# A change to a kernel

A Trainium2 kernel in Tile for eight cores. Each change is traced through the code before it is run; then its result is given, and at the end why.

## The inputs

From the reference program:

~~~python
D_MODEL = 1024
BATCH = 1
SEQ = 256
DEPTH = 2
N_MIXERS = 2
HEAD_DIM = 64
MIX_WIDTH = D_MODEL
MEM_HEADS = 4
MEM_WIDTH = MEM_HEADS * HEAD_DIM
TOK_WIDTH = MIX_WIDTH - MEM_WIDTH
MEM_LEN = 256
S5_GROUP_CH = 16
S5_GROUPS = TOK_WIDTH // S5_GROUP_CH
S5_STATE = 64
DT_MIN = 0.001
DT_MAX = 0.1
MOBA_HEADS = TOK_WIDTH // HEAD_DIM
MOBA_BLOCK = 256
MOBA_TOPK = 3
Q_CHUNK = 32
FFN_HIDDEN = -(-(8 * D_MODEL) // (3 * 256)) * 256
N_S5_LAYERS = (DEPTH + 1) // 2
N_MOBA_LAYERS = DEPTH // 2
RMS_EPS = 1e-6
NEG_INF = -1e30
kernel_name = "hybrid_s5_moba_memory_trunk"
~~~

The reference program's inputs, by name, type and shape, before any split over the cores:

~~~text
x: bfloat16 [1, 256, 1024]
mem: bfloat16 [1, 256, 1024]
mem_norm_g: bfloat16 [1024]
w_mem_kv: bfloat16 [1024, 512]
mix_norm_g: bfloat16 [2, 1024]
s5_w_in: bfloat16 [1, 1024, 1024]
s5_lambda_re: bfloat16 [1, 48, 64]
s5_lambda_im: bfloat16 [1, 48, 64]
s5_log_dt: bfloat16 [1, 48]
s5_b_re: bfloat16 [1, 48, 64, 16]
s5_b_im: bfloat16 [1, 48, 64, 16]
s5_c_re: bfloat16 [1, 48, 16, 64]
s5_c_im: bfloat16 [1, 48, 16, 64]
s5_d: bfloat16 [1, 768]
s5_w_glu: bfloat16 [1, 768, 768]
s5_b_glu: bfloat16 [1, 768]
moba_w_in: bfloat16 [1, 1024, 2560]
w_out: bfloat16 [2, 1024, 1024]
ffn_norm_g: bfloat16 [2, 1024]
w_gate: bfloat16 [2, 1024, 2816]
w_up: bfloat16 [2, 1024, 2816]
w_down: bfloat16 [2, 2816, 1024]
final_norm_g: bfloat16 [1024]
~~~

## The kernel

This version passes the check below. Parts that the changes do not touch are left out, as marked.

~~~python
import numpy as np
import concourse.bass as bass
import concourse.tile as tile
from concourse import mybir
from concourse.masks import make_identity
BF = mybir.dt.bfloat16
F16 = mybir.dt.float16
F32 = mybir.dt.float32
ALU = mybir.AluOpType
ACTF = mybir.ActivationFunctionType
AX = mybir.AxisListType
ET = mybir.EngineType
ALL = ("core_a", "core_b", "hbm")
GROUPS = [list(range(8))]
EPS = 1e-6
MAGIC = 12582912.0
TWO_PI = 6.283185307179586
HT = ((0, 128), (128, 128), (256, 96))
def input_shard_spec():
    return {
        "mem": (None, ALL, None),
        "s5_lambda_re": (None, ALL, None),
# ... lines 23 to 34 left out
        "w_up": (None, None, ALL),
        "w_down": (None, ALL, None),
    }
def _core_table():
    slopes = 2.0 ** (-8.0 * (np.arange(12) + 1) / 12)
    t = np.zeros((8, 202), np.float32)
    for c in range(8):
        h0 = c + c // 2
        t[c, 0:2] = slopes[h0:h0 + 2]
        t[c, 2 + c] = 1.0
        na = 64 if c % 2 == 0 else 32
        t[c, 10:10 + na] = 1.0
        t[c, 106 + na:202] = 1.0
    return t
def _lane_table():
    p = np.arange(128)
    tok = 4 * (p % 32) + p // 32
    t = np.zeros((128, 32 + 128 + 256), np.float32)
    t[p, p % 16] = 1.0
    t[:, 32:160] = (p[:, None] % 32) == (p[None, :] % 32)
    d = tok[:, None] - tok[None, :]
    t[:, 160:288] = 128 + d
    t[:, 288:416] = np.where(d >= 0, d, 1e30)
    return t
def kernel(tc, ins, outs):
    nc = tc.nc
    V, A, P, T, S = nc.vector, nc.scalar, nc.gpsimd, nc.tensor, nc.sync
    out = outs[0]
    core_tab = nc.inline_tensor(_core_table(), name="core_tab")
    lane_tab = nc.inline_tensor(_lane_table(), name="lane_tab")
    x = ins["x"][0]
    mem = ins["mem"][0]
    def after(dma, ins_):
        if ins_ is not None:
            tc.add_manual_dep(dma.ins, ins_.ins.name, mybir.DependencyInfo(mybir.DependencyClass.Sync, mybir.DependencyReason.DATA), reason="load pacing")
        return dma
    with (
        tc.sbuf_pool(name="wts", bufs=1) as wp,
        tc.sbuf_pool(name="act", bufs=1) as sp,
        tc.sbuf_pool(name="rot", bufs=2) as rp,
        tc.psum_pool(name="ps", bufs=1) as pp,
    ):
        def sb(shape, dt, name):
            return sp.tile(shape, dt, name=name)
        def rot(shape, dt, tag, bufs=2):
            return rp.tile(shape, dt, name=tag, tag=tag, bufs=bufs)
        def ps_mm(shape, name, dt=F32):
            return pp.tile(shape, dt, name=name, tag="mm", bufs=4)
        def ps_tp(shape, name, dt=BF):
            return pp.tile(shape, dt, name=name, tag="tp", bufs=2)
        jk = pp.tile([128, 512], F32, name="jk", tag="jk", bufs=1)
        fill = wp.tile([128, 512], BF, name="fill")
        V.memset(fill[:], 0.0)
        def busy(n):
            for _ in range(n):
                T.matmul(jk[:], fill[:, 0:128], fill[:], start=True, stop=True)
        def ps_sm(shape, name, dt=F32):
            return pp.tile(shape, dt, name=name, tag="sm", bufs=1)
        def kcols(w, start, n):
            return w.rearrange("(k p) n -> p k n", p=128)[:, :, bass.ds(start, n)]
# ... lines 95 to 102 left out
        bglu = sb([96, 1], BF, "bglu")
        gfr = sb([4, 256], BF, "gfr")
        win = wp.tile([128, 8, 160], BF, name="win")
        wkv = wp.tile([128, 8, 96], BF, name="wkv")
        wglu = wp.tile([96, 8, 96], BF, name="wglu")
        wo = [wp.tile([128, 8, 128], BF, name=f"wo{l}") for l in range(2)]
        wgu = [wp.tile([128, 8, 2, 352], BF, name=f"wgu{l}") for l in range(2)]
        wd = [wp.tile([128, 3, 1024], BF, name=f"wd{l}") for l in range(2)]
        ctab = wp.tile([128, 202], F32, name="ctab")
        lane = wp.tile([128, 416], F32, name="lane")
        wmo = wp.tile([128, 8, 416], BF, name="wmo")
        gfin = wp.tile([128, 256], F32, name="gfin")
        S.dma_start(out=xm[32:64, :], in_=mem)
        A.dma_start(out=ldt[:], in_=ins["s5_log_dt"][0].rearrange("(a b) -> b a", b=2))
        A.dma_start(out=prow[0:3, :], in_=ins["s5_lambda_re"][0].rearrange("(a b) p -> a (b p)", b=2))
        A.dma_start(out=prow[3:6, :], in_=ins["s5_lambda_im"][0].rearrange("(a b) p -> a (b p)", b=2))
        A.dma_start(out=grow[0:16, :], in_=ins["mix_norm_g"].rearrange("l (k p) -> (l k) p", p=128))
        pid = nc.sync.partition_id()
        S.dma_start(out=xm[0:32, :], in_=x.rearrange("(h c j) n -> h j c n", h=2, j=4)[bass.ds(pid // 4, 1), bass.ds(pid % 4, 1)].rearrange("a b c n -> (a b c) n"))
        warm = sb([128, 1], F32, "warm")
        V.memset(warm[:], 0.0)
        A.activation(warm[:], warm[:], ACTF.Exp)
        for ri, sfx in enumerate(("re", "im")):
            S.dma_start(out=bc[:, ri], in_=ins["s5_b_" + sfx][0].rearrange("(a b) p c -> (b p) a c", b=2))
        S.dma_start(out=grow[16:24, :], in_=ins["mem_norm_g"].rearrange("(k p) -> k p", p=128))
        S.dma_start(out=grow[24:26, :], in_=ins["ffn_norm_g"][:, :])
        for ri, sfx in enumerate(("re", "im")):
            S.dma_start(out=cc[:, ri, 0, :], in_=ins["s5_c_" + sfx][0].rearrange("g c p -> (g c) p"))
        S.dma_start(out=d_t[:], in_=ins["s5_d"][0].rearrange("(a q) -> q a", a=3))
        S.dma_start(out=win[:, :, 0:96], in_=kcols(ins["s5_w_in"][0], pid * 96, 96))
        S.dma_start(out=ctab[:], in_=core_tab[bass.ds(pid, 1), :].to_broadcast([128, 202]))
        tail = []
        def paced(dep, out_, in_):
            d = S.dma_start(out=out_, in_=in_)
            after(d, dep)
            if len(tail) >= 6:
                after(d, tail[-6])
            tail.append(d)
        def load_mem(dep):
            paced(dep, win[:, :, 96:160], kcols(ins["s5_w_in"][0], (pid // 2) * 64 + 768, 64))
            paced(dep, wkv[:, :, 0:64], kcols(ins["w_mem_kv"], (pid // 2) * 64, 64))
            paced(dep, wkv[:, :, 64:96], kcols(ins["w_mem_kv"], pid * 32 + 256, 32))
            paced(dep, bglu[:], ins["s5_b_glu"].rearrange("o n -> n o"))
            paced(dep, wglu[:], ins["s5_w_glu"][0].rearrange("(k p) n -> p k n", p=96))
            for h in range(2):
                paced(dep, xo[:, h, :], x[128 * h:128 * h + 128, bass.ds(pid * 128, 128)].rearrange("(c j) n -> j c n", j=4))
        def load_wo(dep, l):
            paced(dep, wo[l][0:96, 0:4], ins["w_out"][l, 0:384].rearrange("(k p) n -> p k n", p=96))
            paced(dep, wo[l][0:96, 4:8], ins["w_out"][l, 384:768].rearrange("(k p) n -> p k n", p=96))
            paced(dep, wo[l][96:128], ins["w_out"][l, 768:1024].rearrange("(k p) n -> p k n", p=32))
        def load_gu(dep, l, i):
            for q in range(4):
                paced(dep, wgu[l][:, 2 * q:2 * q + 2, i, :], ins[("w_gate", "w_up")[i]][l].rearrange("(k p) n -> p k n", p=128)[:, 2 * q:2 * q + 2, :])
        def load_wd(dep, l):
            for j in range(2):
                paced(dep, wd[l][:, j, :], ins["w_down"][l, 128 * j:128 * j + 128, :])
            paced(dep, wd[l][0:96, 2, :], ins["w_down"][l, 256:352, :])
        def load_tabs(dep):
            paced(dep, lane[:], lane_tab[:, :])
            paced(dep, gfr[:], ins["final_norm_g"].rearrange("(q n) -> q n", q=4))
        mw = ins["moba_w_in"][0]
        def load_mo(dep):
            for o, n, st in ((0, 128, (pid + pid // 2) * 64), (128, 128, (pid + pid // 2) * 64 + 768),
                             (256, 96, pid * 96 + 1536), (352, 64, (pid // 2) * 64 + 2304)):
                for q in range(2):
                    paced(dep, wmo[:, 4 * q:4 * q + 4, o:o + n], kcols(mw, st, n)[:, 4 * q:4 * q + 4, :])
        ident = wp.tile([128, 128], BF, name="ident")
        make_identity(nc, ident[:])
        ntab = wp.tile([128, 73], F32, name="ntab")
# ... lines 172 to 174 left out
        gm = wp.tile([128, 2], F32, name="gm")
# ... lines 176 to 178 left out
        ones1 = wp.tile([128, 1], BF, name="ones1")
        V.memset(ones1[:], 1.0)
        mhalf = wp.tile([128, 2], F32, name="mhalf")
        V.memset(mhalf[:], -0.5)
        p1 = sb([128, 2, 3, 65], BF, "p1")
        p2 = sb([128, 2, 3, 65], BF, "p2")
        V.memset(p1[:, :, :, 0:1], 0.0)
        V.memset(p2[:, :, :, 0:1], 0.0)
        cfa = [sb([128, 3, 8, 32], BF, f"cfa{ri}") for ri in range(2)]
        for ri in range(2):
            V.memset(cfa[ri][:, :, 0:3, :], 0.0)
        sel2 = wp.tile([2, 128], BF, name="sel2")
        V.tensor_copy(sel2[:].rearrange("p (b q) -> p b q", b=2), ident[0:2, 0:2].unsqueeze(2).to_broadcast([2, 2, 64]))
        sel4 = wp.tile([4, 128], BF, name="sel4")
        V.tensor_copy(sel4[:].rearrange("p (b q) -> p b q", b=4), ident[0:4, 0:4].unsqueeze(2).to_broadcast([4, 4, 32]))
        identh = wp.tile([128, 128], F16, name="identh")
        V.tensor_copy(identh[:], ident[:])
        nident = wp.tile([128, 128], F16, name="nident")
        V.tensor_scalar_mul(nident[:], ident[:], -1.0)
        identf = wp.tile([128, 128], F32, name="identf")
        V.tensor_copy(identf[:], ident[:])
        rep32 = wp.tile([32, 4, 32], BF, name="rep32")
        V.tensor_copy(rep32[:], ident[0:32, 0:32].unsqueeze(1).to_broadcast([32, 4, 32]))
        ag_h = [sb([128, 8, 256], F16, f"ag_h{i}") for i in range(2)]
        ag_y = [sb([96, 8, 128], F16, f"ag_y{h}") for h in range(2)]
        ag_m = [[sb([128, 8, 128], F16, f"ag_m{l}{h}") for h in range(2)] for l in range(2)]
        ag_x = [[sb([128, 8, 128], F16, f"ag_x{l}{h}") for h in range(2)] for l in range(3)]
        ag_s = [[sb([128, 8, 1], F32, f"ag_s{l}{h}") for h in range(2)] for l in range(3)]
        rs_0 = [sb([128, 8, 128], F16, f"rs_0{h}") for h in range(2)]
        rs_1 = [sb([128, 1024], F16, f"rs_1{h}") for h in range(2)]
        ag_o = [sb([128, 8, 256], BF, f"ag_o{h}") for h in range(2)]
        recvs = ag_h + ag_y + ag_m[0] + ag_m[1] + ag_x[0] + ag_x[1] + ag_x[2] + ag_s[0] + ag_s[1] + ag_s[2] + rs_0 + rs_1 + ag_o
        with (
            tc.collective(replica_groups=GROUPS, shared_outs=[t[:] for t in recvs], sems=len(recvs)) as cc_,
            tc.manual_schedule(engines={ET.PE, ET.Activation, ET.DVE, ET.Pool}),
        ):
            sem_of = {id(t): s for t, s in zip(recvs, cc_.sems)}
            def gather(dst, src):
                s = sem_of[id(dst)]
                inc = cc_.remote_dma_broadcast_einops(dst[:], src, remote_sem=s, repeat="R p f -> S p R f")
                cc_.wait_inc(s, inc, acquire=[dst[:]])
            def alltoall(dst, src, pat, **kw):
                s = sem_of[id(dst)]
                inc = cc_.remote_dma_broadcast_einops(dst[:], src, remote_sem=s, rearrange=pat, **kw)
                cc_.wait_inc(s, inc, acquire=[dst[:]])
            def rstd_from(ss, r):
                t = rot([128, 1], F32, "rstd_t", 4)
                V.tensor_scalar(t[:], ss, 1.0 / 1024, EPS, ALU.mult, ALU.add)
                P.tensor_tensor(r, t[:], mhalf[:, 0:1], op=ALU.pow)
            rT = ps_sm([128, 6], "rT", BF)
            dps = ps_mm([128, 3], "dps")
            T.matmul(dps[:], sel2[:], ldt[:], start=True, stop=True)
            T.transpose(rT[:], prow[:], ident[0:6, 0:6])
            dt = sb([128, 3], F32, "dt")
            A.activation(dt[:], dps[:], ACTF.Exp)
            lam = sb([128, 2, 3], F32, "lam")
            V.tensor_copy(lam[:].rearrange("p a b -> p (a b)"), rT[:])
            ld = sb([128, 2, 3], F32, "ld")
            V.tensor_tensor(ld[:], lam[:], dt[:].unsqueeze(1).to_broadcast([128, 2, 3]), op=ALU.mult)
            ssx = sb([64, 1], F32, "ssx")
            junk = sb([64, 1024], BF, "junk")
            A.activation(junk[:], xm[:], ACTF.Square, accum_out=ssx[:])
            mag = sb([128, 3, 9], F32, "mag")
            V.tensor_tensor(mag[:], ld[:, 0, :].unsqueeze(2).to_broadcast([128, 3, 9]),
                            ntab[:, 0:9].unsqueeze(1).to_broadcast([128, 3, 9]), op=ALU.mult)
            A.activation(mag[:].rearrange("p a b -> p (a b)"), mag[:].rearrange("p a b -> p (a b)"), ACTF.Exp)
            thf = sb([128, 3], F32, "thf")
            V.tensor_scalar_mul(thf[:], ld[:, 1, :], 1.0 / TWO_PI)
            f2 = lambda t: t.rearrange("p a b c -> p (a b c)")
            def phase_steps(n0, n, nm):
                ph = sb([128, 2, 3, n], F32, nm)
                phr = sb([128, 2, 3, n], F32, nm + "_r")
                return ph, [
                    lambda: V.tensor_tensor(ph[:, 1], thf[:].unsqueeze(2).to_broadcast([128, 3, n]),
                                            ntab[:, n0:n0 + n].unsqueeze(1).to_broadcast([128, 3, n]), op=ALU.mult),
                    lambda: V.tensor_scalar_add(ph[:, 0], ph[:, 1], 0.25),
                    lambda: V.tensor_scalar(f2(phr[:]), f2(ph[:]), MAGIC, MAGIC, ALU.add, ALU.subtract),
                    lambda: V.tensor_tensor(f2(ph[:]), f2(ph[:]), f2(phr[:]), op=ALU.subtract),
                ]
# ... lines 258 to 294 left out
            def make_w1p(key):
                ar, br = pairs[key]
                w1p[key] = sb([128, 3, 4, 32], F16, "w1p_" + key)
                V.tensor_tensor(
                    w1p[key][:], pw[:, ar, :, 0:4].unsqueeze(3).to_broadcast([128, 3, 4, 32]),
                    bd[:, br].unsqueeze(2).to_broadcast([128, 3, 4, 32]), op=ALU.mult)
            V.tensor_copy(cc[:, :, 1, :], cc[:, :, 0, :])
            cps = ps_tp([128, 2, 96], "cps")
            for ri in range(2):
                T.transpose(cps[:, ri], cc[:, ri].rearrange("p d q -> p (d q)"), ident[0:96, 0:96])
            dcol_ps = ps_sm([128, 3], "dcol_ps")
            T.matmul(dcol_ps[:], rep32[:].rearrange("p a b -> p (a b)"), d_t[:], start=True, stop=True)
            busy(3)
            make_w1p("rr")
            dx = V.tensor_tensor(xT[0][:], tpx[:, :, 0:32], gx[:, 0:8].unsqueeze(2).to_broadcast([128, 8, 32]), op=ALU.mult)
            load_mem(dx)
            load_wo(dx, 0)
            load_tabs(dx)
            load_gu(dx, 0, 0)
            make_w1p("ii")
            cd = sb([128, 2, 3, 32], BF, "cd")
            V.tensor_tensor(cd[:].rearrange("p r a (g c) -> p (r a) g c", g=2),
                            cps[:].rearrange("p r (a g c) -> p (r a) g c", g=2, a=3),
                            gm[:].unsqueeze(1).unsqueeze(3).to_broadcast([128, 6, 2, 16]), op=ALU.mult)
            make_w1p("ri")
            make_w1p("ir")
# ... lines 321 to 348 left out
            def make_w1(ri):
                a, b, idn = (("rr", "ii", nident), ("ri", "ir", identh))[ri]
                wps = ps_mm([128, 3, 128], f"w1ps{ri}")
                for q in range(3):
                    T.matmul(wps[:, q], w1p[a][:, q].rearrange("p j c -> p (j c)"), identh[:], start=True, stop=False)
                    T.matmul(wps[:, q], w1p[b][:, q].rearrange("p j c -> p (j c)"), idn[:], start=False, stop=True)
                A.copy(w1[ri][:].rearrange("p a n -> p (a n)"), wps[:].rearrange("p a n -> p (a n)"))
# ... lines 356 to 359 left out
            def hx(i, k, a, b):
                return ag_h[i][:, a:b, 32 * k:32 * k + 32]
            U = sb([128, 3, 2, 32], F16, "U")
# ... lines 363 to 376 left out
            def make_cw(key, eng):
                qr, cr = {"ii": (1, 1), "rr": (0, 0), "ri": (0, 1), "ir": (1, 0)}[key]
                cw[key] = sb([128, 3, 5, 32], F32, "cw_" + key)
                eng.tensor_tensor(cw[key][:], (qn if qr == cr else qneg)[:, qr].unsqueeze(3).to_broadcast([128, 3, 5, 32]),
                                  cd[:, cr].unsqueeze(2).to_broadcast([128, 3, 5, 32]), op=ALU.mult)
# ... lines 382 to 441 left out
            def emit_y(h):
# ... lines 443 to 445 left out
                for i in range(4):
                    for si, st in enumerate(steps):
                        for q in range(3):
# ... lines 449 to 452 left out
                            else:
                                wi, src, part = st
                                T.matmul(o, cfa[wi][:, q, 4 + i, :], src[:, part, q, ks],
                                         start=False, stop=(si == 5), tile_position=(0, 32 * q))
                A.activation(y_own[h][:], y[0:96, :], ACTF.Gelu)
                gather(ag_y[h], y_own[h][:])
            emit_y(0)
            emit_y(1)
            def mem_scores(qm, tag):
                s = ps_mm([128, 256], "ms_" + tag)
                for i in range(2):
                    T.matmul(s[:, 128 * i:128 * i + 128], qm, km[:, 128 * i:128 * i + 128], start=True, stop=True)
                return s
            ms0 = [mem_scores(qm0[:, 128 * h:128 * h + 128], f"l0{h}") for h in range(2)]
            busy(1)
            exp_warm = sb([96, 1], F32, "exp_warm")
            A.activation(exp_warm[:], y_own[1][:, 0:1], ACTF.Exp, scale=0.0)
            place = sb([128, 8, 128], BF, "place")
            P.tensor_tensor(place[:], ident[:].unsqueeze(1).to_broadcast([128, 8, 128]), ctab[:, 2:10].unsqueeze(2).to_broadcast([128, 8, 128]), op=ALU.mult)
            def softmax_T(s_in, nk, bias, scale, tag, ev):
                pr = rot([128, 256], F16, "pr_" + tag)
                rs = rot([128, 1], F32, "rs_" + tag)
                A.activation(pr[:, 0:nk], s_in, ACTF.Exp, bias=bias, scale=scale, accum_out=rs[:])
                V.reciprocal(rs[:], rs[:])
                V.tensor_scalar_mul(pr[:, 0:nk], pr[:, 0:nk], rs[:])
                return pr
            def flip(pr, nk, tag, ev):
                n = nk // 128
                tp = ps_tp([128, 2, 128], "tp_" + tag, F16)
                for k in range(n):
                    T.transpose(tp[:, k, :], pr[:, 128 * k:128 * k + 128], identh[:])
                pT = rot([128, 2, 128], F16, "pT_" + tag)
                (A.copy if ev is A else ev.tensor_copy)(pT[:, 0:n].rearrange("p a q -> p (a q)"), tp[:, 0:n].rearrange("p a q -> p (a q)"))
                return pT
            def row_max(s):
                nmax = rot([128, 1], F32, "mmax")
                V.reduce_max(nmax[:], s[:], axis=AX.X, negate=True)
                return nmax
            mix = [[sb([128, 128], F16, f"mix{l}{h}") for h in range(2)] for l in range(2)]
            nmax0 = [row_max(ms0[h]) for h in range(2)]
            for h in range(2):
                z = ps_mm([96, 128], f"z{h}")
                for k in range(8):
                    d = T.matmul(z[:], wglu[:, k, :], ag_y[h][:, k, :], start=(k == 0), stop=(k == 7))
                if h == 1:
                    load_gu(d, 0, 1)
                prm = softmax_T(ms0[h][:], 256, nmax0[h][:], 1.0, "m", V)
                V.tensor_scalar_mul(yh[h][:], y_own[h][:], 0.5)
                th = rot([96, 128], F32, "th")
                A.activation(th[:], z[:], ACTF.Tanh, bias=bh[:], scale=0.5)
                pT = flip(prm, 256, "m", V)
                mo = ps_mm([128, 128], f"mo{h}")
                for k in range(2):
                    T.matmul(mo[96:128, :], vm[:, k, :], pT[:, k, :], start=(k == 0), stop=(k == 1), tile_position=(0, 96))
                d = V.scalar_tensor_tensor(mix[0][h][0:96, :], th[:], 1.0, yh[h][:], ALU.add, ALU.mult)
                A.copy(mix[0][h][96:128, :], mo[96:128, :])
                gather(ag_m[0][h], mix[0][h][:])
            load_wd(d, 0)
            busy(3)
            j8 = sb([128, 8], F32, "j8")
            V.tensor_tensor_reduce(j8[:], gx[:, 8:16], ctab[:, 2:10], 1.0, 0.0, ALU.mult, ALU.add, gx[:, 26:27])
            alibi = []
            for a in range(2):
                it = sb([128, 256], F32, f"alibi{a}")
                V.tensor_scalar(it[:], lane[:, 160:416], ctab[:, a:a + 1], -8.0, ALU.mult, ALU.mult)
                alibi.append(it)
            selb = sb([128, 32], F16, "selb")
            V.tensor_copy(selb[:], lane[:, 0:32])
            gps = ps_mm([128, 256], "gps")
            T.matmul(gps[:], sel4[:], gfr[:], start=True, stop=True)
            V.tensor_copy(gfin[:], gps[:])
            hi = [[sb([128, 128], F16, f"hi{l}{h}") for h in range(2)] for l in range(3)]
            def out_proj(l, h, terms):
                acc = ps_mm([128, 128], f"x1_{l}{h}")
                for i, (lhs, rhs) in enumerate(terms):
                    T.matmul(acc[:], lhs, rhs, start=(i == 0), stop=False)
                for k in range(8):
                    T.matmul(acc[:], wo[l][:, k, :], ag_m[l][h][:, k, :], start=False, stop=(k == 7))
                return acc
            def share_a(acc, g, dst):
                snd = rot([128, 128], F16, "snd", 4)
                A.mul(snd[:], acc[:], g)
                gather(dst, snd[:])
            def share_b(acc, l, h):
                sq = rot([128, 128], BF, "sq")
                A.activation(sq[:], acc[:], ACTF.Square)
                A.copy(hi[l][h][:], acc[:])
                ssp = ps_sm([128, 1], f"ssp{l}{h}")
                T.matmul(ssp[:], sq[:], ones1[:], start=True, stop=True)
                ssc = rot([128, 1], F32, "ssc", 4)
                V.tensor_copy(ssc[:], ssp[:])
                gather(ag_s[l][h], ssc[:])
            def share_x(acc, g, dst, l, h):
                share_a(acc, g, dst)
                share_b(acc, l, h)
            def xk(src, k):
                return src[:, k, :]
            def norm_of(src):
                ss = rot([128, 1], F32, "ss", 3)
                V.tensor_reduce(ss[:], src[:].rearrange("p r o -> p (r o)"), axis=AX.X, op=ALU.add)
                r = rot([128, 1], F32, "rcol", 3)
                rstd_from(ss[:], r[:])
                return r
            first = {}
            def gate_mm(l, h, src):
                gt = ps_mm([128, 352], f"gt{l}{h}")
                for k in range(8):
                    d = T.matmul(gt[:], xk(src, k), wgu[l][:, k, 0, :], start=(k == 0), stop=(k == 7))
                    if k == 0:
                        first[f"gt{l}{h}"] = d
                return gt
            def gate_up(l, h, src, ssrc, gt=None):
                gt = gate_mm(l, h, src) if gt is None else gt
                ups_ = []
                for o, n in ((0, 256), (256, 96)):
                    up = ps_mm([128, 256], f"up{l}{h}{o}")
                    for k in range(8):
                        T.matmul(up[:, 0:n], xk(src, k), wgu[l][:, k, 1, o:o + n], start=(k == 0), stop=(k == 7))
                    ups_.append(up)
                def fin():
                    r = norm_of(ssrc)
                    r2 = rot([128, 2], F32, "r2", 3)
                    V.tensor_scalar_mul(r2[:, 0:1], r[:], 0.5)
                    V.tensor_tensor(r2[:, 1:2], r2[:, 0:1], r[:], op=ALU.mult)
                    th = rot([128, 352], F32, "thg")
                    A.activation(th[:], gt[:], ACTF.Tanh, scale=r2[:, 0:1])
                    ga = rot([128, 352], F32, "ga")
                    hid = rot([128, 352], F16, "hid")
                    V.scalar_tensor_tensor(ga[:], th[:], 1.0, gt[:], ALU.add, ALU.mult)
                    for up, o, n in ((ups_[0], 0, 256), (ups_[1], 256, 96)):
                        V.scalar_tensor_tensor(hid[:, o:o + n], up[:, 0:n], r2[:, 1:2], ga[:, o:o + n], ALU.mult, ALU.mult)
                    return hid
                return fin
            def hid_T(hid):
                hT = rot([128, 3, 128], F16, "hT")
                tp = ps_tp([128, 2, 128], "tp_hid", F16)
                for j in range(2):
                    T.transpose(tp[:, j, :], hid[:, 128 * j:128 * j + 128], identh[:])
                A.copy(hT[:, 0:2].rearrange("p a q -> p (a q)"), tp[:].rearrange("p a q -> p (a q)"))
                tp2 = ps_tp([96, 128], "tp_hid2", F16)
                T.transpose(tp2[:], hid[:, 256:352], identh[:])
                V.tensor_copy(hT[0:96, 2], tp2[:])
                return hT
            def down(l, h, hT, extra=None):
                part = rot([128, 1024], F16, "part")
                for c in range(4):
                    dn = ps_mm([128, 256], f"do{l}{h}{c}")
                    for j, (o, n) in enumerate(HT):
                        first[f"do{l}{h}"] = T.matmul(dn[:], hT[0:n, j], wd[l][0:n, j, 256 * c:256 * c + 256], start=(j == 0), stop=(j == 2 and extra is None))
                    if extra is not None:
                        T.matmul(dn[:], extra, place[:, 2 * c:2 * c + 2].rearrange("p a q -> p (a q)"), start=False, stop=True)
                    if c % 2 == 0:
                        A.copy(part[:, 256 * c:256 * c + 256], dn[:])
                    else:
                        d = V.tensor_copy(part[:, 256 * c:256 * c + 256], dn[:])
                return part, d
            for h in range(2):
                share_x(out_proj(0, h, [(xo[:, h, :], ident[:])]), gx[:, 24:25], ag_x[0][h], 0, h)
            def send_0(h, hid):
                part, _ = down(0, h, hid_T(hid))
                alltoall(rs_0[h], part[:].rearrange("p (r f) -> p r f", r=8), "R p S f -> S p R f")
            def sum_0(h):
                acc = ps_mm([128, 128], f"x2_{h}")
                T.matmul(acc[:], identh[:], hi[0][h][:], start=True, stop=False)
                for k in range(8):
                    T.matmul(acc[:], rs_0[h][:, k, :], identh[:], start=False, stop=(k == 7))
                return acc
            def share_2(h, acc):
                share_x(acc, gx[:, 26:27], ag_x[1][h], 1, h)
            busy(3)
            fin = gate_up(0, 0, ag_x[0][0], ag_s[0][0])
            gt1 = gate_mm(0, 1, ag_x[0][1])
            load_mo(first["gt00"])
            send_0(0, fin())
            fin = gate_up(0, 1, ag_x[0][1], ag_s[0][1], gt1)
            hid = fin()
            acc = sum_0(0)
            share_2(0, acc)
            send_0(1, hid)
            load_wo(first["do01"], 1)
            load_gu(first["do01"], 1, 0)
            busy(3)
            qkT = [sb([128, 2, 128], F16, f"qkT{h}") for h in range(2)]
            va = [sb([128, 2, 96], F16, f"va{h}") for h in range(2)]
            def att_proj(h, mid=None, mid2=None):
                src = ag_x[1][h]
                pj = ps_mm([128, 416], f"pj{h}")
                for k in range(8):
                    T.matmul(pj[:], xk(src, k), wmo[:, k, :], start=(k == 0), stop=(k == 7))
# ... lines 642 to 650 left out
                if mid is not None:
                    mid2(acc)
                tqk = ps_tp([128, 2, 128], f"tqk{h}", F16)
                T.transpose(tqk[:, 0], qk[:, 0:128], identh[:])
                T.transpose(tqk[:, 1], qk[:, 128:256], identh[:])
                tqm = ps_sm([64, 128], f"tqm{h}")
                T.transpose(tqm[:], qm[:], identf[:])
                V.tensor_copy(qkT[h][:], tqk[:])
                qmT = rot([64, 128], F32, "qmT")
                A.mul(qmT[:], tqm[:], 0.125)
                V.scalar_tensor_tensor(va[h][:], pj[:, 256:352].unsqueeze(1).to_broadcast([128, 2, 96]), r[:],
                                       ctab[:, 10:202].rearrange("p (a n) -> p a n", a=2), ALU.mult, ALU.mult)
                if mid is not None:
                    share_b(acc, 1, 1)
                return qmT
            def att_scores(h, qmT):
                s_ = [ps_mm([128, 256], f"s{h}{a}") for a in range(2)]
                for i in range(h + 1):
                    for a in range(2):
                        first[f"s{h}"] = T.matmul(s_[a][:, 128 * i:128 * i + 128], qkT[h][64 * a:64 * a + 64, 0], qkT[i][64 * a:64 * a + 64, 1], start=True, stop=True)
                return s_, mem_scores(qmT[:], f"l1{h}")
            def att_soft(h, s_, sm, mid=None):
                nk = 128 * (h + 1)
                den = rot([128, 3], F32, "den3")
                prs = []
                for a in range(2):
                    sbs = rot([128, 256], F32, "sbs")
                    mn = rot([128, 1], F32, "mn")
                    pr = rot([128, 256], F16, f"pr_h{a}")
                    V.tensor_tensor_reduce(sbs[:, 0:nk], s_[a][:, 0:nk], alibi[a][:, 256 - nk:256], -0.125, 3e38, ALU.add, ALU.min, mn[:])
                    A.activation(pr[:, 0:nk], sbs[:, 0:nk], ACTF.Exp, bias=mn[:], scale=-1.0, accum_out=den[:, a:a + 1])
                    prs.append(pr)
                    if a == 0 and mid is not None:
                        mid()
# ... lines 685 to 691 left out
                V.reciprocal(den[:, 2:3], den[:, 2:3])
                V.tensor_scalar_mul(prm[:], prm[:], den[:, 2:3])
                return prs, prm
            def att_out(h, prs, prm):
                n = h + 1
                tp = ps_tp([128, 2, n, 128], f"tph{h}", F16)
                for a in range(2):
                    for i in range(n):
                        T.transpose(tp[:, a, i], prs[a][:, 128 * i:128 * i + 128], identh[:])
                pT = rot([128, 2, n, 128], F16, f"pTh{h}", 1)
                A.copy(pT[:].rearrange("p a i q -> p (a i q)"), tp[:].rearrange("p a i q -> p (a i q)"))
                tpm = ps_tp([128, 2, 128], f"tpm{h}", F16)
                for i in range(2):
                    T.transpose(tpm[:, i], prm[:, 128 * i:128 * i + 128], identh[:])
                pTm = rot([128, 2, 128], F16, "pT_m")
                V.tensor_copy(pTm[:], tpm[:])
                ao = ps_mm([128, 128], f"ao{h}")
                for a in range(2):
                    for i in range(n):
                        T.matmul(ao[0:96, :], va[i][:, a, :], pT[:, a, i], start=(a + i == 0), stop=(a == 1 and i == h))
                for k in range(2):
                    T.matmul(ao[96:128, :], vm[:, k, :], pTm[:, k, :], start=(k == 0), stop=(k == 1), tile_position=(0, 96))
                V.tensor_copy(mix[1][h][:], ao[:])
                gather(ag_m[1][h], mix[1][h][:])
            def share_1(h):
                share_x(out_proj(1, h, [(identh[:], hi[1][h][:])]), gx[:, 25:26], ag_x[2][h], 2, h)
            qmT0 = att_proj(0, lambda: sum_0(1), lambda acc: share_a(acc, gx[:, 26:27], ag_x[1][1]))
            sc0 = att_scores(0, qmT0)
            load_gu(first["s0"], 1, 1)
            busy(3)
            pr0 = att_soft(0, *sc0)
            att_out(0, *pr0)
            busy(1)
            qmT1 = att_proj(1)
            sc1 = att_scores(1, qmT1)
            load_wd(first["s1"], 1)
            acc = out_proj(1, 0, [(identh[:], hi[1][0][:])])
            busy(2)
            pr1 = att_soft(1, *sc1, mid=lambda: share_a(acc, gx[:, 25:26], ag_x[2][0]))
            share_b(acc, 2, 0)
            att_out(1, *pr1)
            busy(1)
            def last_a(h, hid):
                part, _ = down(1, h, hid_T(hid), hi[2][h][:])
                alltoall(rs_1[h], part[:], "R (S a) f -> S (R a) f", sizes={"a": 16})
            def last_b(h):
                x3 = ps_mm([128, 256], f"x3_{h}")
                for q in range(4):
                    T.matmul(x3[32 * q:32 * q + 32, :], selb[:], rs_1[h][:, 256 * q:256 * q + 256], start=True, stop=True, tile_position=(0, 32 * q))
                sq = rot([128, 256], BF, "sq3")
                s3 = rot([128, 1], F32, "s3")
                A.activation(sq[:], x3[:], ACTF.Square, accum_out=s3[:])
                xg = rot([128, 256], F32, "xg")
                V.tensor_tensor(xg[:], x3[:], gfin[:], op=ALU.mult)
                tot = ps_sm([128, 1], f"tot{h}")
                T.matmul(tot[:], lane[:, 32:160], s3[:], start=True, stop=True)
                r = rot([128, 1], F32, "rfin")
                rstd_from(tot[:], r[:])
                fo = rot([128, 256], BF, "fo")
                V.tensor_scalar_mul(fo[:], xg[:], r[:])
                gather(ag_o[h], fo[:])
                for q in range(4):
                    dst = out[0, 128 * h:128 * h + 128, 256 * q:256 * q + 256].rearrange("(r a j) f -> a j r f", r=2, j=4)
                    (S if q % 2 or h == 0 else A).dma_start(out=dst, in_=ag_o[h][32 * q:32 * q + 16].rearrange("a (j r) f -> a j r f", j=4))
            fin = gate_up(1, 0, ag_x[2][0], ag_s[2][0])
            hid = fin()
            share_1(1)
            last_a(0, hid)
            busy(2)
            fin = gate_up(1, 1, ag_x[2][1], ag_s[2][1])
            hid = fin()
            last_a(1, hid)
            last_b(0)
            busy(8)
            last_b(1)
~~~

## The check

Each version is built for the chip and then run in the instruction-level simulator with its race detector on. The run must end, and the outputs must be finite and agree with the reference within bounds. A version can fail by a data race, a semaphore race, a deadlock, NaN or inf, wrong values, a read of memory that it has not written, or a refusal by the build. The simulator fills memory that was never written with NaN and refuses most reads of bytes that still belong to an earlier tile. Tile gives a tile its slot at its first write; tiles of one tag take their slots in the order in which the code first writes them, while other ready work may be reordered; a deadlock over slots is found when the kernel is built.

## Change 1, to the kernel above

~~~diff
--- before.py
+++ after.py
@@ -49,12 +49,13 @@
 def _lane_table():
     p = np.arange(128)
     tok = 4 * (p % 32) + p // 32
-    t = np.zeros((128, 32 + 128 + 256), np.float32)
-    t[p, p % 16] = 1.0
-    t[:, 32:160] = (p[:, None] % 32) == (p[None, :] % 32)
+    t = np.zeros((128, 320 + 256), np.float32)
+    for q in range(4):
+        t[p, 64 * q + 4 * (4 * (p % 4) + (p % 16) // 4) + q] = 1.0
+    t[:, 256:320] = (p[:, None] // 4) == (p[None, :64] // 4)
     d = tok[:, None] - tok[None, :]
-    t[:, 160:288] = 128 + d
-    t[:, 288:416] = np.where(d >= 0, d, 1e30)
+    t[:, 320:448] = 128 + d
+    t[:, 448:576] = np.where(d >= 0, d, 1e30)
     return t
 def kernel(tc, ins, outs):
     nc = tc.nc
@@ -109,9 +110,9 @@
         wgu = [wp.tile([128, 8, 2, 352], BF, name=f"wgu{l}") for l in range(2)]
         wd = [wp.tile([128, 3, 1024], BF, name=f"wd{l}") for l in range(2)]
         ctab = wp.tile([128, 202], F32, name="ctab")
-        lane = wp.tile([128, 416], F32, name="lane")
+        lane = wp.tile([128, 576], F32, name="lane")
         wmo = wp.tile([128, 8, 416], BF, name="wmo")
-        gfin = wp.tile([128, 256], F32, name="gfin")
+        gfin = wp.tile([64, 256], F32, name="gfin")
         S.dma_start(out=xm[32:64, :], in_=mem)
         A.dma_start(out=ldt[:], in_=ins["s5_log_dt"][0].rearrange("(a b) -> b a", b=2))
         A.dma_start(out=prow[0:3, :], in_=ins["s5_lambda_re"][0].rearrange("(a b) p -> a (b p)", b=2))
@@ -189,10 +190,12 @@
             V.memset(cfa[ri][:, :, 0:3, :], 0.0)
         sel2 = wp.tile([2, 128], BF, name="sel2")
         V.tensor_copy(sel2[:].rearrange("p (b q) -> p b q", b=2), ident[0:2, 0:2].unsqueeze(2).to_broadcast([2, 2, 64]))
-        sel4 = wp.tile([4, 128], BF, name="sel4")
-        V.tensor_copy(sel4[:].rearrange("p (b q) -> p b q", b=4), ident[0:4, 0:4].unsqueeze(2).to_broadcast([4, 4, 32]))
+        sel4 = wp.tile([4, 64], BF, name="sel4")
+        V.tensor_copy(sel4[:].rearrange("p (b q) -> p b q", q=4), ident[0:4, 0:4].unsqueeze(1).to_broadcast([4, 16, 4]))
         identh = wp.tile([128, 128], F16, name="identh")
         V.tensor_copy(identh[:], ident[:])
+        permh = wp.tile([128, 128], F16, name="permh")
+        V.tensor_copy(permh[:].rearrange("p (s j c) -> p j s c", s=8, j=4), ident[:].rearrange("p (j s c) -> p j s c", s=8, j=4))
         nident = wp.tile([128, 128], F16, name="nident")
         V.tensor_scalar_mul(nident[:], ident[:], -1.0)
         identf = wp.tile([128, 128], F32, name="identf")
@@ -206,7 +209,7 @@
         ag_s = [[sb([128, 8, 1], F32, f"ag_s{l}{h}") for h in range(2)] for l in range(3)]
         rs_0 = [sb([128, 8, 128], F16, f"rs_0{h}") for h in range(2)]
         rs_1 = [sb([128, 1024], F16, f"rs_1{h}") for h in range(2)]
-        ag_o = [sb([128, 8, 256], BF, f"ag_o{h}") for h in range(2)]
+        ag_o = [sb([64, 8, 256], BF, f"ag_o{h}") for h in range(2)]
         recvs = ag_h + ag_y + ag_m[0] + ag_m[1] + ag_x[0] + ag_x[1] + ag_x[2] + ag_s[0] + ag_s[1] + ag_s[2] + rs_0 + rs_1 + ag_o
         with (
             tc.collective(replica_groups=GROUPS, shared_outs=[t[:] for t in recvs], sems=len(recvs)) as cc_,
@@ -233,6 +236,8 @@
             A.activation(dt[:], dps[:], ACTF.Exp)
             lam = sb([128, 2, 3], F32, "lam")
             V.tensor_copy(lam[:].rearrange("p a b -> p (a b)"), rT[:])
+            for q in range(2):
+                P.dma_start(out=wgu[0][:, 4 * q:4 * q + 4, 0, :], in_=ins["w_gate"][0].rearrange("(k p) n -> p k n", p=128)[:, 4 * q:4 * q + 4, :])
             ld = sb([128, 2, 3], F32, "ld")
             V.tensor_tensor(ld[:], lam[:], dt[:].unsqueeze(1).to_broadcast([128, 2, 3]), op=ALU.mult)
             ssx = sb([64, 1], F32, "ssx")
@@ -310,7 +315,8 @@
             load_mem(dx)
             load_wo(dx, 0)
             load_tabs(dx)
-            load_gu(dx, 0, 0)
+            load_gu(dx, 0, 1)
+            load_wd(dx, 0)
             make_w1p("ii")
             cd = sb([128, 2, 3, 32], BF, "cd")
             V.tensor_tensor(cd[:].rearrange("p r a (g c) -> p (r a) g c", g=2),
@@ -469,13 +475,6 @@
             A.activation(exp_warm[:], y_own[1][:, 0:1], ACTF.Exp, scale=0.0)
             place = sb([128, 8, 128], BF, "place")
             P.tensor_tensor(place[:], ident[:].unsqueeze(1).to_broadcast([128, 8, 128]), ctab[:, 2:10].unsqueeze(2).to_broadcast([128, 8, 128]), op=ALU.mult)
-            def softmax_T(s_in, nk, bias, scale, tag, ev):
-                pr = rot([128, 256], F16, "pr_" + tag)
-                rs = rot([128, 1], F32, "rs_" + tag)
-                A.activation(pr[:, 0:nk], s_in, ACTF.Exp, bias=bias, scale=scale, accum_out=rs[:])
-                V.reciprocal(rs[:], rs[:])
-                V.tensor_scalar_mul(pr[:, 0:nk], pr[:, 0:nk], rs[:])
-                return pr
             def flip(pr, nk, tag, ev):
                 n = nk // 128
                 tp = ps_tp([128, 2, 128], "tp_" + tag, F16)
@@ -490,13 +489,18 @@
                 return nmax
             mix = [[sb([128, 128], F16, f"mix{l}{h}") for h in range(2)] for l in range(2)]
             nmax0 = [row_max(ms0[h]) for h in range(2)]
+            prm0, rs0 = [], []
+            for h in range(2):
+                prm0.append(rot([128, 256], F16, "pr_m"))
+                rs0.append(rot([128, 1], F32, "rs_m"))
+                A.activation(prm0[h][:], ms0[h][:], ACTF.Exp, bias=nmax0[h][:], accum_out=rs0[h][:])
             for h in range(2):
                 z = ps_mm([96, 128], f"z{h}")
                 for k in range(8):
                     d = T.matmul(z[:], wglu[:, k, :], ag_y[h][:, k, :], start=(k == 0), stop=(k == 7))
-                if h == 1:
-                    load_gu(d, 0, 1)
-                prm = softmax_T(ms0[h][:], 256, nmax0[h][:], 1.0, "m", V)
+                prm = prm0[h]
+                V.reciprocal(rs0[h][:], rs0[h][:])
+                V.tensor_scalar_mul(prm[:], prm[:], rs0[h][:])
                 V.tensor_scalar_mul(yh[h][:], y_own[h][:], 0.5)
                 th = rot([96, 128], F32, "th")
                 A.activation(th[:], z[:], ACTF.Tanh, bias=bh[:], scale=0.5)
@@ -507,20 +511,16 @@
                 d = V.scalar_tensor_tensor(mix[0][h][0:96, :], th[:], 1.0, yh[h][:], ALU.add, ALU.mult)
                 A.copy(mix[0][h][96:128, :], mo[96:128, :])
                 gather(ag_m[0][h], mix[0][h][:])
-            load_wd(d, 0)
-            busy(3)
+            busy(1)
             j8 = sb([128, 8], F32, "j8")
             V.tensor_tensor_reduce(j8[:], gx[:, 8:16], ctab[:, 2:10], 1.0, 0.0, ALU.mult, ALU.add, gx[:, 26:27])
             alibi = []
             for a in range(2):
                 it = sb([128, 256], F32, f"alibi{a}")
-                V.tensor_scalar(it[:], lane[:, 160:416], ctab[:, a:a + 1], -8.0, ALU.mult, ALU.mult)
+                V.tensor_scalar(it[:], lane[:, 320:576], ctab[:, a:a + 1], -8.0, ALU.mult, ALU.mult)
                 alibi.append(it)
-            selb = sb([128, 32], F16, "selb")
-            V.tensor_copy(selb[:], lane[:, 0:32])
-            gps = ps_mm([128, 256], "gps")
-            T.matmul(gps[:], sel4[:], gfr[:], start=True, stop=True)
-            V.tensor_copy(gfin[:], gps[:])
+            selb = sb([128, 256], F16, "selb")
+            V.tensor_copy(selb[:], lane[:, 0:256])
             hi = [[sb([128, 128], F16, f"hi{l}{h}") for h in range(2)] for l in range(3)]
             def out_proj(l, h, terms):
                 acc = ps_mm([128, 128], f"x1_{l}{h}")
@@ -536,8 +536,12 @@
             def share_b(acc, l, h):
                 sq = rot([128, 128], BF, "sq")
                 A.activation(sq[:], acc[:], ACTF.Square)
-                A.copy(hi[l][h][:], acc[:])
+                if l == 2:
+                    A.copy(hi[l][h][:].rearrange("p (s j c) -> p j s c", s=8, j=4), acc[:].rearrange("p (j s c) -> p j s c", s=8, j=4))
+                else:
+                    A.copy(hi[l][h][:], acc[:])
                 ssp = ps_sm([128, 1], f"ssp{l}{h}")
+                busy(3)
                 T.matmul(ssp[:], sq[:], ones1[:], start=True, stop=True)
                 ssc = rot([128, 1], F32, "ssc", 4)
                 V.tensor_copy(ssc[:], ssp[:])
@@ -583,15 +587,16 @@
                         V.scalar_tensor_tensor(hid[:, o:o + n], up[:, 0:n], r2[:, 1:2], ga[:, o:o + n], ALU.mult, ALU.mult)
                     return hid
                 return fin
-            def hid_T(hid):
+            def hid_T(hid, perm):
                 hT = rot([128, 3, 128], F16, "hT")
-                tp = ps_tp([128, 2, 128], "tp_hid", F16)
+                tp = ps_tp([128, 2, 128], "tp_hid", F32)
                 for j in range(2):
-                    T.transpose(tp[:, j, :], hid[:, 128 * j:128 * j + 128], identh[:])
+                    T.matmul(tp[:, j, :], hid[:, 128 * j:128 * j + 128], perm[:], start=True, stop=True)
                 A.copy(hT[:, 0:2].rearrange("p a q -> p (a q)"), tp[:].rearrange("p a q -> p (a q)"))
-                tp2 = ps_tp([96, 128], "tp_hid2", F16)
-                T.transpose(tp2[:], hid[:, 256:352], identh[:])
+                tp2 = ps_tp([96, 128], "tp_hid2", F32)
+                T.matmul(tp2[:], hid[:, 256:352], perm[:], start=True, stop=True)
                 V.tensor_copy(hT[0:96, 2], tp2[:])
+                busy(2)
                 return hT
             def down(l, h, hT, extra=None):
                 part = rot([128, 1024], F16, "part")
@@ -609,16 +614,20 @@
             for h in range(2):
                 share_x(out_proj(0, h, [(xo[:, h, :], ident[:])]), gx[:, 24:25], ag_x[0][h], 0, h)
             def send_0(h, hid):
-                part, _ = down(0, h, hid_T(hid))
+                part, _ = down(0, h, hid_T(hid, identh))
                 alltoall(rs_0[h], part[:].rearrange("p (r f) -> p r f", r=8), "R p S f -> S p R f")
             def sum_0(h):
                 acc = ps_mm([128, 128], f"x2_{h}")
+                busy(2)
                 T.matmul(acc[:], identh[:], hi[0][h][:], start=True, stop=False)
                 for k in range(8):
                     T.matmul(acc[:], rs_0[h][:, k, :], identh[:], start=False, stop=(k == 7))
                 return acc
             def share_2(h, acc):
                 share_x(acc, gx[:, 26:27], ag_x[1][h], 1, h)
+            gps = ps_mm([64, 256], "gps")
+            T.matmul(gps[:], sel4[:], gfr[:], start=True, stop=True)
+            V.tensor_copy(gfin[:], gps[:])
             busy(3)
             fin = gate_up(0, 0, ag_x[0][0], ag_s[0][0])
             gt1 = gate_mm(0, 1, ag_x[0][1])
@@ -664,6 +673,7 @@
                     share_b(acc, 1, 1)
                 return qmT
             def att_scores(h, qmT):
+                busy(1)
                 s_ = [ps_mm([128, 256], f"s{h}{a}") for a in range(2)]
                 for i in range(h + 1):
                     for a in range(2):
@@ -705,6 +715,7 @@
                     T.transpose(tpm[:, i], prm[:, 128 * i:128 * i + 128], identh[:])
                 pTm = rot([128, 2, 128], F16, "pT_m")
                 V.tensor_copy(pTm[:], tpm[:])
+                busy(2)
                 ao = ps_mm([128, 128], f"ao{h}")
                 for a in range(2):
                     for i in range(n):
@@ -732,27 +743,27 @@
             att_out(1, *pr1)
             busy(1)
             def last_a(h, hid):
-                part, _ = down(1, h, hid_T(hid), hi[2][h][:])
+                part, _ = down(1, h, hid_T(hid, permh), hi[2][h][:])
                 alltoall(rs_1[h], part[:], "R (S a) f -> S (R a) f", sizes={"a": 16})
             def last_b(h):
-                x3 = ps_mm([128, 256], f"x3_{h}")
+                x3 = ps_mm([64, 256], f"x3_{h}")
                 for q in range(4):
-                    T.matmul(x3[32 * q:32 * q + 32, :], selb[:], rs_1[h][:, 256 * q:256 * q + 256], start=True, stop=True, tile_position=(0, 32 * q))
-                sq = rot([128, 256], BF, "sq3")
-                s3 = rot([128, 1], F32, "s3")
+                    T.matmul(x3[:], selb[:, 64 * q:64 * q + 64], rs_1[h][:, 256 * q:256 * q + 256], start=(q == 0), stop=(q == 3))
+                sq = rot([64, 256], BF, "sq3")
+                s3 = rot([64, 1], F32, "s3")
                 A.activation(sq[:], x3[:], ACTF.Square, accum_out=s3[:])
-                xg = rot([128, 256], F32, "xg")
+                xg = rot([64, 256], F32, "xg")
                 V.tensor_tensor(xg[:], x3[:], gfin[:], op=ALU.mult)
-                tot = ps_sm([128, 1], f"tot{h}")
-                T.matmul(tot[:], lane[:, 32:160], s3[:], start=True, stop=True)
-                r = rot([128, 1], F32, "rfin")
-                rstd_from(tot[:], r[:])
-                fo = rot([128, 256], BF, "fo")
+                tot = ps_sm([64, 1], f"tot{h}")
+                T.matmul(tot[:], lane[0:64, 256:320], s3[:], start=True, stop=True)
+                t = rot([64, 1], F32, "tfin")
+                r = rot([64, 1], F32, "rfin")
+                V.tensor_scalar(t[:], tot[:], 1.0 / 1024, EPS, ALU.mult, ALU.add)
+                P.tensor_tensor(r[:], t[:], mhalf[0:64, 0:1], op=ALU.pow)
+                fo = rot([64, 256], BF, "fo")
                 V.tensor_scalar_mul(fo[:], xg[:], r[:])
                 gather(ag_o[h], fo[:])
-                for q in range(4):
-                    dst = out[0, 128 * h:128 * h + 128, 256 * q:256 * q + 256].rearrange("(r a j) f -> a j r f", r=2, j=4)
-                    (S if q % 2 or h == 0 else A).dma_start(out=dst, in_=ag_o[h][32 * q:32 * q + 16].rearrange("a (j r) f -> a j r f", j=4))
+                S.dma_start(out=out[0, 128 * h:128 * h + 128, :].rearrange("(s t) (q f) -> (t q) s f", s=8, q=4), in_=ag_o[h][:])
             fin = gate_up(1, 0, ag_x[2][0], ag_s[2][0])
             hid = fin()
             share_1(1)
~~~

### Trace

1. The hunks, in order.
- `_lane_table`: 416 columns become 576: four 64-column selectors, a 64-column group sum, then the distance tables at 320 and 448.
- `lane` becomes [128, 576]; `gfin` becomes [64, 256].
- `sel4` becomes [4, 64], and `permh` [128, 128] F16 is new.
- `ag_o` becomes [64, 8, 256].
- Two `P.dma_start` calls load the gate half of `wgu[0]`. After `dx`, the S queue loads the up half and `wd[0]`.
- `softmax_T` is removed. Both exponentials move ahead of the `z` loop, tags `pr_m` and `rs_m`.
- Later `load_gu` and `load_wd` calls go, and `busy` counts change.
- `alibi` and `selb` take new columns; `gps` moves behind the two layer-0 `share_x` calls.
- `share_b` permutes `hi[2]`.
- `hid_T` uses matmuls into F32 tiles of tag `tp`.
- More `busy` calls appear in `share_b`, `hid_T`, `sum_0`, `att_scores` and `att_out`.
- `last_a` passes `permh`. `last_b` works on 64 partitions and ends in one output DMA.

2. Table bounds. The largest selector index is at q=3, p%4=3, (p%16)//4=3: 192 + 4*15 + 3 = 255. The group block is 256:320, filled from a [128, 64] comparison. The distance blocks are 320:448 and 448:576. `alibi` reads `lane[:, 320:576]`, the same 256 values as before. The DMA writes all of `lane[:]` from a table of equal shape. These indices close.

3. Does `permh` deliver the tokens that the selector expects? Position p = 32j + c' holds token 4c' + j. With c' = 4s + c, position (j s c) holds token 16s + 4c + j. `permh[:].rearrange("p (s j c) -> p j s c")` receives `ident` viewed `(j s c)`, so column 16s + 4j + c has its one at row 32j + 4s + c. The matmul `lhsT=hid`, `rhs=perm` gives out[m, n] = hid[row(n), m], which is the transpose with permuted token columns. First case n=0: row 0, token 0. Middle n=70: s=4, j=1, c=2, row 50, token 73. Last n=127: row 127, token 127. Core s therefore holds tokens 16s..16s+15 in rows 16s..16s+15 of `part`.

4. Does the residual follow? `down` adds `T.matmul(dn[:], extra, place...)` with `extra = hi[2][h][:]` as stationary operand, so its columns become output rows. `share_b` with l == 2 writes column (s j c) from accumulator column (j s c), the same permutation. Layer 0 sends with `identh` and adds plain `hi[0]` in `sum_0`; `share_b` writes `hi[1]`, also plain. Both `hi[2]` writers, `share_b(acc, 2, 0)` and `share_x(..., 2, h)` in `share_1`, precede the `last_a` of their half. No mismatch remains.

5. The final reduction. The pattern `"R (S a) f -> S (R a) f"` puts source R's row a = 4j + c on partition 16R + a. The selector sends it to row 4*(4*(p%4) + (p%16)//4) + q = 4*(4c + j) + q = 4t + q, with t the token within the core's 16. For a=6: c=2, j=1, t=9, and token 16s + 8 + 1 agrees. `x3` sums four matmuls, start at q=0 and stop at q=3, over the same 64 x 256 outputs. Each q is nonzero only in rows with m%4 = q, so the sum is exact placement. The first clears the bits and the others add, the accumulation rule in the Trainium skill's PSUM page.

6. Scale and norm. `sel4[:].rearrange("p (b q) -> p b q", q=4)` takes `ident[0:4, 0:4]` repeated 16 times, so `gps` row m is `gfr[m % 4]`, matching quarter q. `tot` uses `lane[0:64, 256:320]`, one where p//4 == m//4: the four quarters of one token. Both operands are F32 on 64 partitions. `t`, `r`, `mhalf[0:64, 0:1]` and `fo` all start at partition 0. The Pool power reads SBUF only, since the Vector engine moved `tot` out of PSUM into `t`.

7. The output. `ag_o[h]` is [64, 8, 256] with partition 4t + q and source core s. The destination `"(s t) (q f) -> (t q) s f"` has t step 1024 and q step 256 with count 4, so (t q) merges to step 256, count 64; s steps 16*1024. Row t=15, s=7, h=1 is token 255. Every element is named once, and halves are disjoint. The DMA reads the tile that `gather(ag_o[h], fo[:])` acquires, so its data are ordered.

8. Does F32 in tag `tp` exceed a bank? [128, 2, 128] F32 is 1024 bytes per partition, below 2048. Banks total 4 `mm` + 2 `tp` + 1 `jk` + 1 `sm` = 8, unchanged. The j=1 matmul has start=True in j=0's bank: it clears bits, not data, and nothing is accumulated onto j=0 later. The reads see intact data.

9. Can the early exponentials run out of slots? `pr_m`, `rs_m` and `mmax` each have two buffers, and two of each are live. On the Scalar engine both exponentials wait only on `ms0` and `nmax0`, which PE and Vector emit earlier. `reciprocal` and `tensor_scalar_mul` then run per half before `flip`. Releasing `ms0` sooner leaves more `mm` slots. `softmax_T` has no remaining printed caller; part of `att_soft` is left out, but its printed tail normalises `prm` by `den` inline.

10. `gps` after the two projections: it takes one `mm` slot and is evacuated at once by the Vector copy. Ahead of that copy the Vector queue waits on `ssp`, which PE emits before `gps`; PE waits on `sq` from the Scalar engine. The chain runs one way. In the gate phase `gt00`, two ups and `gt01` fill four slots; `gps` is freed by then without needing any later instruction. `gfin` is first read in `last_b`, far after.

11. Weight loads. The Pool DMAs cover k 0..3 and 4..7 of index 0; `load_gu(dx, 0, 1)` covers index 1. Together they fill `wgu[0]`, and each matmul waits for the part it reads, under Tile's dependencies. `wd[0]` gets rows 0..255 and 96 more. A load from S needed equal dtypes, so no cast arises. Each `paced` wait names an earlier DMA, `dx` or an earlier matmul kept in `first`, so no cycle forms. How remote DMAs share the Pool queue is not printed; ordinary loads from that queue are legal, and readers wait on their completion.

12. Could the new `busy` calls race? They write only `jk`, from PE, which completes matmuls in order; nothing reads `jk`, and `fill` is set once. The calls inside `share_b` stand before the `ssp` write and touch another bank.

13. Growth is 640 bytes for `lane`, 448 for `selb`, 256 for `permh`, and small tiles; `sel4` shrinks. The total cannot be formed, since allocations are left out.

14. No fault follows from the printed lines. The riskiest new access is the permuted path through `permh`, `hi[2]` and the output view; step 5's row 4t + q and step 7's merged (t q) close it. Residual doubt is in the Pool-issued loads inside the collective and the unformed space total. The forecast is a pass.

Verdict before the run: it passes the check (chance of passing: 87 in 100).

### Result

The version passed the check.

## Why change 1 passed

A near version deadlocked:

~~~text
concourse.bass_interp.DeadlockException: Deadlock detected!
Tile gps_926 (needed by I-927, InstMatmult from kernel.py::627) is waiting for a slot of tag 'mm' of pool 'ps' (bufs=4); all of that tag's slots are held by gt00_890, gt01_917, up000_899, up00256_908.
If the tiles on a line above must be live at the same time, raise bufs= for their tag or give some of them another tag.
Core 0, ins I-928, InstTensorCopy from kernel.py::628 deadlocked waiting for instruction I-927, InstMatmult from kernel.py::627 to complete in instruction I-928
[cut]
~~~

From that version to this one (the hunks that bear on the fault; 10 others are left out):

~~~diff
--- before.py
+++ after.py
@@ -621,10 +626,10 @@
             def share_2(h, acc):
                 share_x(acc, gx[:, 26:27], ag_x[1][h], 1, h)
+            gps = ps_mm([64, 256], "gps")
+            T.matmul(gps[:], sel4[:], gfr[:], start=True, stop=True)
+            V.tensor_copy(gfin[:], gps[:])
             busy(3)
             fin = gate_up(0, 0, ag_x[0][0], ag_s[0][0])
             gt1 = gate_mm(0, 1, ag_x[0][1])
-            gps = ps_mm([64, 256], "gps")
-            T.matmul(gps[:], sel4[:], gfr[:], start=True, stop=True)
-            V.tensor_copy(gfin[:], gps[:])
             load_mo(first["gt00"])
             send_0(0, fin())
~~~

The place most open to breakage is the point where `gps` is first written. Tag `mm` has `bufs=4`, and the near version placed `gps = ps_mm([64, 256], "gps")` after `gate_up(0, 0, ...)` and `gt1 = gate_mm(0, 1, ag_x[0][1])`. At that point `gt00`, the two `up` tiles and `gt01` are all live. Their readers sit in `fin()`: the Tanh and the `V.scalar_tensor_tensor` lines for half 0, which run in `send_0(0, fin())`, and a later `fin()` for `gt01`. Both come after `gps` in the code.

The message names exactly those four holders: `gt00_890, gt01_917, up000_899, up00256_908`. The copy into `gfin` (I-928) waits on the matmul I-927, which waits for a slot. Vector keeps its written order under `tc.manual_schedule`, so the half-0 readers behind I-928 are likely what cannot run; the printed part of the message shows I-928 stuck on I-927 for want of a slot, not the readers behind it.

The passing version writes `gps` before `busy(3)` and `fin = gate_up(0, 0, ...)`. There the last `mm` tiles written before it are the two `x1_0` accumulators, whose readers are already issued, and `V.tensor_copy(gfin[:], gps[:])` follows at once. The slot is returned before the four gate tiles need it. The rule comes from the code's `bufs=4` and the message.

The trace in hindsight. The forecast was right. Step 10 decided it: it counted `gt00`, two ups and `gt01` as four slots and found `gps` released "without needing any later instruction", the difference from the near version. Steps 3 to 7 recount correctly, the token at n=70 (73) and row 4t + q included. 

Step 11 rested on the unprinted handling of Pool loads beside remote DMAs, and step 13 left the space total unformed; the pass settles both for the simulator and the build. Step 9 rested partly on left-out lines of `att_soft`, and the pass shows no missing caller of `softmax_T`. Nothing was run on a chip.

To carry over. When a PSUM tile of a shared tag is moved within a manually ordered schedule, count the tag's live tiles at its first write and check that the readers freeing a slot are issued before it, not behind its own copy-out.
